# A change to a kernel

A Trainium2 kernel in Tile. Each change is traced through the code before it is run; then its result is given, and at the end why.

## The reference

~~~python
import jax, jax.numpy as jnp
from jax import lax
import numpy as np
D_MODEL = 1024
BATCH = 1
SEQ = 1024
DEPTH = 2
CHUNK = 64
N_A_LAYERS = DEPTH // 2
N_B_LAYERS = DEPTH - N_A_LAYERS
GMLP_BLOCK = 128
GMLP_WIDTH = D_MODEL
GMLP_GROUPS = 8
GMLP_GROUP_DIM = GMLP_WIDTH // GMLP_GROUPS
N_HEADS = 16
HEAD_DIM = D_MODEL // N_HEADS
LEFT_CHUNKS = 8
BAND = (LEFT_CHUNKS + 1) * CHUNK
PAD = LEFT_CHUNKS * CHUNK
REL_CLIP = 128
REL_SIZE = 2 * REL_CLIP + 1
D_FF = ((8 * D_MODEL // 3 + 127) // 128) * 128
CONV_WIDTH = 3
EPS = 1e-6
NEG_INF = -1e30
kernel_name = "hybrid_gmlp_chunkattn_yoco_convffn"
def rmsnorm(x, g):
    xf = x.astype(jnp.float32)
    y = xf * lax.rsqrt(jnp.mean(xf * xf, axis=-1, keepdims=True) + EPS)
    return (y * g.astype(jnp.float32)).astype(x.dtype)
def gmlp_mixer(h, w_in, v_norm_g, w_s, b_s, w_out):
    B, S, _ = h.shape
    z = jax.nn.gelu(h @ w_in)
    u, v = jnp.split(z, 2, axis=-1)
    v = rmsnorm(v, v_norm_g)
    pos_chunk = jnp.arange(GMLP_BLOCK) // CHUNK
    mask = pos_chunk[:, None] >= pos_chunk[None, :]
    w = jnp.where(mask[None], w_s, 0)
    v = v.reshape(B, S // GMLP_BLOCK, GMLP_BLOCK, GMLP_GROUPS, GMLP_GROUP_DIM)
    s = jnp.einsum('gij,bnjgc->bnigc', w, v) + b_s.T[None, None, :, :, None]
    out = u * s.reshape(B, S, GMLP_WIDTH)
    return out @ w_out
def chunk_attention(h, k, v, w_q, rel_bias, w_o):
    B, S, _ = h.shape
    nc = S // CHUNK
    scale = HEAD_DIM ** -0.5
    q = (h @ w_q).reshape(B, nc, CHUNK, N_HEADS, HEAD_DIM) * scale
    qc = jnp.moveaxis(q, 1, 0)
    kp = jnp.pad(k, ((0, 0), (PAD, 0), (0, 0), (0, 0)))
    vp = jnp.pad(v, ((0, 0), (PAD, 0), (0, 0), (0, 0)))
    qi = jnp.arange(CHUNK)[:, None]
    kj = jnp.arange(BAND)[None, :]
    rel_idx = jnp.clip(qi - kj + PAD, -REL_CLIP, REL_CLIP) + REL_CLIP
    bias = rel_bias[:, rel_idx].astype(jnp.float32)
    def one_chunk(args):
        c, qb = args
        start = c * CHUNK
        kb = lax.dynamic_slice_in_dim(kp, start, BAND, axis=1)
        vb = lax.dynamic_slice_in_dim(vp, start, BAND, axis=1)
        sc = jnp.einsum('bqhd,bkhd->bhqk', qb, kb).astype(jnp.float32) + bias
        valid = (start - PAD + jnp.arange(BAND)) >= 0
        sc = jnp.where(valid[None, None, None, :], sc, NEG_INF)
        p = jax.nn.softmax(sc, axis=-1).astype(vb.dtype)
        return jnp.einsum('bhqk,bkhd->bqhd', p, vb)
    o = lax.map(one_chunk, (jnp.arange(nc), qc))
    o = jnp.moveaxis(o, 0, 1).reshape(B, S, N_HEADS * HEAD_DIM)
    return o @ w_o
def conv_ffn(h, w_in, conv_w, conv_b, w_down):
    a = h @ w_in
    C = a.shape[-1]
    a = lax.conv_general_dilated(
        a, conv_w[:, None, :].astype(a.dtype), window_strides=(1,),
        padding=[(CONV_WIDTH - 1, 0)], dimension_numbers=('NWC', 'WIO', 'NWC'),
        feature_group_count=C) + conv_b
    up, gate = jnp.split(a, 2, axis=-1)
    return (jax.nn.silu(gate) * up) @ w_down
def setup_inputs(seed: int = 0) -> dict:
    key = jax.random.key(seed)
    ks = jax.random.split(key, 20)
    nrm = lambda k, shape, s: jax.random.normal(k, shape, jnp.float32) * s
    gain = lambda k, shape: 1.0 + nrm(k, shape, 0.02)
    HD = N_HEADS * HEAD_DIM
    return {
        "x": nrm(ks[0], (BATCH, SEQ, D_MODEL), 1.0),
        "a_norm_g": gain(ks[1], (N_A_LAYERS, D_MODEL)),
        "a_w_in": nrm(ks[2], (N_A_LAYERS, D_MODEL, 2 * GMLP_WIDTH), D_MODEL ** -0.5),
        "a_v_norm_g": gain(ks[3], (N_A_LAYERS, GMLP_WIDTH)),
        "a_w_s": nrm(ks[4], (N_A_LAYERS, GMLP_GROUPS, GMLP_BLOCK, GMLP_BLOCK), GMLP_BLOCK ** -0.5),
        "a_b_s": 1.0 + nrm(ks[5], (N_A_LAYERS, GMLP_GROUPS, GMLP_BLOCK), 0.01),
        "a_w_out": nrm(ks[6], (N_A_LAYERS, GMLP_WIDTH, D_MODEL), GMLP_WIDTH ** -0.5),
        "kv_norm_g": gain(ks[7], (D_MODEL,)),
        "w_kv": nrm(ks[8], (D_MODEL, 2 * HD), D_MODEL ** -0.5),
        "b_norm_g": gain(ks[9], (N_B_LAYERS, D_MODEL)),
        "b_w_q": nrm(ks[10], (N_B_LAYERS, D_MODEL, HD), D_MODEL ** -0.5),
        "b_rel_bias": nrm(ks[11], (N_B_LAYERS, N_HEADS, REL_SIZE), 0.5),
        "b_w_o": nrm(ks[12], (N_B_LAYERS, HD, D_MODEL), HD ** -0.5),
        "f_norm_g": gain(ks[13], (DEPTH, D_MODEL)),
        "f_w_in": nrm(ks[14], (DEPTH, D_MODEL, 2 * D_FF), D_MODEL ** -0.5),
        "f_conv_w": nrm(ks[15], (DEPTH, CONV_WIDTH, 2 * D_FF), CONV_WIDTH ** -0.5),
        "f_conv_b": nrm(ks[16], (DEPTH, 2 * D_FF), 0.01),
        "f_w_down": nrm(ks[17], (DEPTH, D_FF, D_MODEL), D_FF ** -0.5),
        "final_norm_g": gain(ks[18], (D_MODEL,)),
    }
def reference(x, a_norm_g, a_w_in, a_v_norm_g, a_w_s, a_b_s, a_w_out,
              kv_norm_g, w_kv, b_norm_g, b_w_q, b_rel_bias, b_w_o,
              f_norm_g, f_w_in, f_conv_w, f_conv_b, f_w_down, final_norm_g):
    B, S, _ = x.shape
    h = x
    k_shared = v_shared = None
    for l in range(DEPTH):
        if l < N_A_LAYERS:
            h = h + gmlp_mixer(rmsnorm(h, a_norm_g[l]), a_w_in[l], a_v_norm_g[l],
                               a_w_s[l], a_b_s[l], a_w_out[l])
        else:
            if l == N_A_LAYERS:
                kv = rmsnorm(h, kv_norm_g) @ w_kv
                k_shared, v_shared = jnp.split(kv, 2, axis=-1)
                k_shared = k_shared.reshape(B, S, N_HEADS, HEAD_DIM)
                v_shared = v_shared.reshape(B, S, N_HEADS, HEAD_DIM)
            j = l - N_A_LAYERS
            h = h + chunk_attention(rmsnorm(h, b_norm_g[j]), k_shared, v_shared,
                                    b_w_q[j], b_rel_bias[j], b_w_o[j])
        h = h + conv_ffn(rmsnorm(h, f_norm_g[l]), f_w_in[l], f_conv_w[l],
                         f_conv_b[l], f_w_down[l])
    return rmsnorm(h, final_norm_g)
_drawn_inputs = setup_inputs
def setup_inputs(seed=0):
    import zlib
    import numpy as np
    out = dict(_drawn_inputs(seed))
    spreads = {}
    factors = {'a_norm_g': 2.825,
     'a_v_norm_g': 6.2,
     'a_b_s': 8.0,
     'kv_norm_g': 8.0,
     'b_norm_g': 8.0,
     'f_norm_g': 3.267,
     'f_conv_b': 6.822,
     'final_norm_g': 8.412,
     'b_rel_bias': 3.492}
    for name, (base, spread) in spreads.items():
        noise = np.random.default_rng([zlib.crc32(name.encode()), seed]).standard_normal(out[name].shape)
        drawn = base * np.exp(spread * noise) if base else spread * noise
        out[name] = __import__('jax').numpy.asarray(drawn.astype(out[name].dtype))
    for name, factor in factors.items():
        out[name] = (out[name] * factor).astype(out[name].dtype)
    return out
~~~

## The kernel

This version passes the check below. Parts that the changes do not touch are left out, as marked.

~~~python
from contextlib import ExitStack
from itertools import cycle
import numpy as np
import concourse.bass as bass
import concourse.tile as tile
from concourse import mybir
from concourse._compat import with_exitstack
F32 = mybir.dt.float32
F32R = mybir.dt.float32r
AF = mybir.ActivationFunctionType
ALU = mybir.AluOpType
AX = mybir.AxisListType
PSUM = bass.MemoryType.PSUM
DRAM = bass.MemoryType.DRAM
P = 128
T = 1024
D = 1024
H = 512
KD = D // P
NB = T // P
FF = 2816
NF = FF // P
NP = NF // 2
NH = 16
START = 58
LAG = 2
EPS = 1e-6
NEG = -1e30
C_AG, C_VG, C_KVG, C_BG, C_FG = 0, 8, 16, 24, 32
C_CW = 48
C_CB = C_CW + 2 * 3 * 2 * NF
C_B256 = C_CB + 2 * 2 * NF
C_N = C_B256 + NH
def f32(ap):
    return ap.bitcast(F32)
@with_exitstack
def trunk(ctx: ExitStack, tc: tile.TileContext, x, a_win, a_wv, a_wst, a_bs, a_wout, w_kv, w_q, w_o,
          f_win, f_wdown, bias, cst, consts, fgain, out):
    nc = tc.nc
    V, S, G = nc.vector, nc.scalar, nc.gpsimd
# ... lines 41 to 43 left out
    def tick(n=H):
        clock[0] += max(n / 2400, 0.107) + 0.0025
        if inside[0]:
            return
        inside[0] = True
        while pending and pending[0][0] <= clock[0]:
            pending.pop(0)[2]()
        inside[0] = False
    def put_off(us, fn):
        pending.append((clock[0] + us, len(pending), fn))
        pending.sort(key=lambda e: e[0])
    def catch_up():
        while pending:
            pending.pop(0)[2]()
    cp = ctx.enter_context(tc.tile_pool(name="cp", bufs=1))
    yp = ctx.enter_context(tc.tile_pool(name="yp", bufs=16))
    wp = ctx.enter_context(tc.tile_pool(name="wp", bufs=4))
    dp = ctx.enter_context(tc.tile_pool(name="dp", bufs=1, space=DRAM))
    psum = {}
    def open_psum(n, bufs, small=4):
        psum["ctx"], psum["n"] = ExitStack(), n
        psum["a"] = psum["ctx"].enter_context(tc.tile_pool(name="pj", bufs=bufs, space=PSUM, reuse_waits="tile"))
        open_small(small)
    def open_small(bufs=4):
        psum["s"] = psum["ctx"].enter_context(tc.tile_pool(name="sm", bufs=bufs, space=PSUM, reuse_waits="tile"))
    raws = {}
    def open_raw(bufs):
        raws["ctx"] = ExitStack()
        raws["p"] = raws["ctx"].enter_context(tc.tile_pool(name="wr", bufs=bufs, reuse_waits="tile"))
    def new_raw(shape, name="raw"):
        return raws["p"].tile(shape, F32, tag="raw", name=name)
    def open_places():
        psum["ctx"], psum["turn"] = ExitStack(), ExitStack()
        psum["up"], psum["gate"] = [None] * 2, [None] * 2
        for i, ctx, side in ((0, "ctx", "right"), (1, "turn", "left")):
            pool = psum[ctx].enter_context(tc.tile_pool(name=f"pl{i}", bufs=1, space=PSUM, side=side, reuse_waits="tile"))
            for n in ("up", "gate"):
                psum[n][i] = pool.tile([P, T], F32, tag=n, name=n)
        psum["banks"] = cycle([psum["gate"][1][:, hs] for hs in halves])
    def close_psum():
        psum["ctx"].close()
    def psA(name):
        return psum["a"].tile([P, psum["n"]], F32, tag="ps", name=name)
    def psS(name):
        if "banks" in psum:
            return next(psum["banks"])
        return psum["s"].tile([P, H], F32, tag="ps", name=name)
    cc = cp.tile([P, C_N], F32, name="cc")
    ident = cp.tile([P, P], F32, name="ident")
    ones = cp.tile([P, P], F32, name="ones")
    mhalf = cp.tile([P, NB], F32, name="mhalf")
# ... lines 95 to 98 left out
    def col(c):
        return cc[:, c:c + 1]
    def split(hi, lo, src, eng=V):
        behind[S] = S.copy(hi, src)
        return eng.tensor_tensor(lo, src, f32(hi), op=ALU.subtract)
    class Halves:
        def __init__(self, tiles):
            self.tiles = [t.rearrange("p (k c) -> p k c", c=P) for t in tiles]
        def __getitem__(self, i):
            return self.tiles[i[1] // 4][i[0], i[1] % 4, i[2]]
    def new_w():
        return wp.tile([P, H], F32R, tag="whi", name="whi"), wp.tile([P, H], F32R, tag="wlo", name="wlo")
    def load_w(src, gain=None, pool=None, new=None, lo=None):
# ... lines 112 to 116 left out
        if pool:
            w = tuple(pool.tile([P, T], F32R, tag=n, name=n).rearrange("p (k c) -> p k c", c=P) for n in ("whi", "wlo"))
# ... lines 119 to 124 left out
    def proj(ps, w, xs):
        for _ in products(ps, w, xs, range(KD), KD - 1):
            pass
# ... lines 128 to 143 left out
    halves = [slice(0, H), slice(H, T)]
    def rstd_of(sums, n, pool):
        v = pool.tile([P, NB], F32, tag="st", name="st")
        r = pool.tile([P, NB], F32, tag="st", name="st")
        behind["mean"] = V.tensor_scalar(v[:, :n], sums, 1.0 / D, EPS, op0=ALU.mult, op1=ALU.add)
        behind[G] = G.tensor_tensor(r[:, :n], v[:, :n], mhalf[:, :n], op=ALU.pow)
        return r
    def spread(r, pool):
        dg = pool.tile([P, 4, P], F32, tag="f", name="dg")
        V.tensor_tensor(dg, ident.unsqueeze(1).broadcast_to([P, 4, P]),
                        r[:, 0:4].unsqueeze(2).broadcast_to([P, 4, P]), op=ALU.mult)
        bc = psS("bc")
        nc.tensor.matmul(bc, ones, dg.rearrange("p a b -> p (a b)"), start=True, stop=True)
        return bc
    accs = [2]
    def square_sum(acc, h, m, pool, cs=slice(0, H), apart=False):
        if m < 2:
            acc.append(pool.tile([P, H], F32, tag="acc", name="acc", bufs=accs[0]))
            S.activation(acc[m], h, AF.Square)
            return
        sq = pool.tile([P, H], F32, tag="f", name="sq")
# ... lines 165 to 173 left out
    def rstd_rows(acc, pool, then, cs=slice(0, H)):
        pt = psS("pm")
        sums = [acc[0][:, cs], *([acc[1][:, cs]] if len(acc) > 2 and cs.start else []), *acc[2:]]
        n = (cs.stop - cs.start) // P
        for k, a in enumerate(sums):
            for i in range(n):
                nc.tensor.matmul(pt[:, i:i + 1], a[:, i * P:(i + 1) * P], ones[:, 0:1], start=k == i == 0,
                                 stop=k == len(sums) - 1, skip_group_check=True)
                tick(0)
        then(rstd_of(pt[:, :n], n, pool))
    def new_y():
        return yp.tile([P, H], F32R, tag="yh", name="yh"), yp.tile([P, H], F32R, tag="yl", name="yl")
    def norm_tile(h, bc, k, gain, pool):
        y = pool.tile([P, H], F32, tag="f", name="y")
        if gain is None:
            V.tensor_tensor(y, h, bc, op=ALU.mult)
        else:
            V.scalar_tensor_tensor(y, h, col(gain + k), bc, op0=ALU.mult, op1=ALU.mult)
        yh, yl = new_y()
        lo = split(yh, yl, y, V if k % 2 else G)
        if k == KD - 1:
            behind[V] = lo
        return yh, yl
    class Row:
        def __init__(self, parts):
            self.parts = parts
        def __getitem__(self, i):
            t = i[1].start // H
            return self.parts[t][i[0], i[1].start - t * H:i[1].stop - t * H]
    def new_h(pool):
        q = {jt: pool.tile([P, 4, H], F32, name="h%d%d" % jt) for jt in ((0, 1), (1, 0), (1, 1), (0, 0))}
        return q, [Row([q[k // 4, t][:, k % 4, :] for t in range(2)]) for k in range(KD)]
    def norm(h, acc, t, gain, ys):
        def scale(r):
            bc = spread(r, npl)
            def tile_k(k):
                ys[t][k] = norm_tile(h[k][:, halves[t]], bc, k, gain, npl)
            for k in range(KD):
                put_off(0.9 * k, lambda k=k: tile_k(k))
        put_off(8.5, lambda: rstd_rows(acc, npl, lambda r: put_off(2.9 if t else 6.0, lambda: scale(r))))
    LEFT = {1: "A11", 2: "A12", 3: "S4", 4: "A22", 5: "S1", 6: "S2", 7: "S3"}
    RIGHT = {1: "B11", 2: "B21", 3: "B22", 4: "T4", 5: "T1", 6: "T2", 7: "T3"}
    tpool, late = {}, []
    def new_x():
        return {n: [None] * 4 for n in ("B12", *RIGHT.values())}
    def new_t():
        return tuple(tpool["p"].tile([P, H], F32R, tag=n, name=n) for n in ("th", "tl"))
    def norm_first(h, acc, gain, X):
        def scale(r):
            bc = spread(r, npl)
            def tile_k(k):
                y = h[k][:, halves[0]]
                V.scalar_tensor_tensor(y, y, col(gain + k), bc, op0=ALU.mult, op1=ALU.mult)
                X["B21" if k >= 4 else "B11"][k % 4] = b = new_y()
                split(*b, y, V if k % 2 else G)
            for k in range(KD):
                put_off(0.9 * k, lambda k=k: tile_k(k))
        put_off(4.0, lambda: rstd_rows(acc, npl, lambda r: put_off(6.0, lambda: scale(r))))
# ... lines 232 to 234 left out
            def ys_of(k):
                return [[h[i][:, hs] for hs in halves] for i in (k, k + 4)]
            def part(n, k, new, y, eng=V):
                X[n][k] = b = new()
                split(*b, y, eng)
            def row(work, parts):
                for k, fn in enumerate(work):
                    fn(k)
                    if k:
                        parts(k - 1)
                parts(len(work) - 1)
            def scaled(k):
                y = h[k][:, halves[1]]
                V.scalar_tensor_tensor(y, y, col(gain + k), bc, op0=ALU.mult, op1=ALU.mult)
            def t1(k):
                (y11, y12), _ = ys_of(k)
                V.tensor_tensor(y11, y12, y11, op=ALU.subtract)
            def t2(k):
                (y11, y12), (y21, y22) = ys_of(k)
                V.tensor_tensor(y12, y22, y12, op=ALU.subtract)
                V.tensor_tensor(y22, y22, y11, op=ALU.subtract)
                G.tensor_tensor(y21, y21, y22, op=ALU.subtract)
# ... lines 257 to 264 left out
    def product(ps, w, xs, first):
        wh, wl = (a.rearrange("p (k c) -> p k c", c=P) for a in w)
        for k in range(4):
            while xs[k] is None:
                pending.pop(0)[2]()
            nc.tensor.matmul(ps, wh[:, k, :], xs[k][0], start=first and k == 0, stop=False, skip_group_check=True)
            tick()
            nc.tensor.matmul(ps, wl[:, k, :], xs[k][0], start=False, stop=False, skip_group_check=True)
            tick()
        for k in range(4):
            nc.tensor.matmul(ps, wh[:, k, :], xs[k][1], start=False, stop=k == 3, skip_group_check=True)
            tick()
    def block_sum(A, n, new, eng):
        if n not in A:
            a, b, op = {"S1": ("A21", "A22", ALU.add), "S2": ("S1", "A11", ALU.subtract),
                        "S3": ("A11", "A21", ALU.subtract), "S4": ("A12", "S2", ALU.subtract)}[n]
            a, b = block_sum(A, a, new, eng), block_sum(A, b, new, eng)
            A[n] = new()
            eng.tensor_tensor(A[n], a, b, op=op)
        return A[n]
    h_ctx = ExitStack()
    hp = h_ctx.enter_context(tc.tile_pool(name="hp", bufs=1, side="right", reuse_waits="tile"))
    npool_ctx = ExitStack()
    npl = npool_ctx.enter_context(tc.tile_pool(name="npl", bufs=3, side="right", reuse_waits="tile"))
    h_all, h = new_h(hp)
    hsave = [dp.tile([KD, P, T], F32, name=f"hsave{i}") for i in range(3)]
    open_psum(H, 4)
    open_raw(3)
    X = new_x()
    with tc.tile_pool(name="a1", bufs=1, reuse_waits="tile") as a1, \
            tc.tile_pool(name="a2", bufs=2, reuse_waits="tile") as a2, \
            tc.tile_pool(name="a8", bufs=8, reuse_waits="tile") as a8:
        ws = a1.tile([P, KD, 2 * P], F32R, name="ws")
        bsb = a1.tile([P, KD, P], F32, name="bsb")
        def load_x(t):
            st = a2.tile([P, 4], F32, tag="xst", name="xst")
            st2 = a2.tile([P, 4, 2], F32, tag="xst2", name="xst2")
            xs = [[a8.tile([P, H], F32, tag="x", name="xt") for j in range(2)] for i in range(4)]
            def load(i, j):
                return nc.sync.dma_start(xs[i][j], x[t * H + i * P:t * H + (i + 1) * P, halves[j]])
            def transpose(k, ps):
                for i in range(4):
                    nc.tensor.transpose(ps[:, i * P:(i + 1) * P], xs[i][k // 4][:, (k % 4) * P:(k % 4 + 1) * P], ident)
                    tick(0)
                (V.tensor_copy if k % 2 else S.copy)(h[k][:, halves[t]], ps)
            def transpose_block(i, j, ps, copy):
                for k in range(4):
                    nc.tensor.transpose(ps[:, k * P:(k + 1) * P], xs[i][j][:, k * P:(k + 1) * P], ident)
                    tick(0)
                copy(h_all[j, t][:, :, i * P:(i + 1) * P], ps.rearrange("p (k c) -> p k c", c=P))
            def part(k, c0=0, c1=H):
                hk = h[k][:, t * H + c0:t * H + c1]
                if ys[t][k] is None:
                    ys[t][k] = new_y()
                yh, yl = (y[:, c0:c1] for y in ys[t][k])
                hi = S.activation(yh, hk, AF.Copy, scale=col(C_AG + k))
                V.scalar_tensor_tensor(yl, hk, col(C_AG + k), f32(yh), op0=ALU.mult, op1=ALU.subtract)
                return hi
            def stats():
                for i in range(4):
                    for j in range(2):
                        junk = npl.tile([P, H], F32, tag="f", name="sq")
                        S.activation(junk, xs[i][j], AF.Square, accum_out=st2[:, i, j:j + 1])
                V.tensor_reduce(st, st2, axis=AX.X, op=ALU.add)
                return rstd_of(st, 4, npl)
            return load, transpose, transpose_block, part, stats
        def first_rstd(r):
            rb = a2.tile([P, H], F32, tag="rb", name="rb")
            S.copy(rb, spread(r, npl))
            return rb
        class Columns:
            def __init__(self, c):
                self.cs, self.w, self.raw = halves[c], [None] * KD, {}
            def load(self, k, raw=None):
                raw = new_raw([P, 2, H]) if raw is None else raw
                nc.sync.dma_start(raw, a_wv[k * P:(k + 2) * P, self.cs].rearrange("(j p) c -> p j c", p=P))
                self.raw[k], self.raw[k + 1] = raw[:, 0, :], raw[:, 1, :]
            def split(self, k, w=None):
                self.w[k] = w or new_y()
                split(*self.w[k], self.raw[k])
            def early(self, k):
                self.load(k)
                for j in range(2):
                    self.split(k + j, new_w())
        def by_tile(ps, lhs, rhs):
            for k in range(KD):
                while rhs(k) is None:
                    pending.pop(0)[2]()
                (ah, al), (bh, bl) = lhs(k), rhs(k)
                for i, (a, b) in enumerate(((ah, bh), (ah, bl), (al, bh))):
                    nc.tensor.matmul(ps, a, b, start=k == i == 0, stop=k == KD - 1 and i == 2)
                    tick()
        def gate(t, r, rb, cols, between):
            vst = a2.tile([P, 4, 2], F32, tag="vst", name="vst")
            vms = a2.tile([P, 4], F32, tag="vms", name="vms")
            vs, vr = [None] * 2, []
            for c in range(2):
                vs[c] = a2.tile([P, 4, H], F32, tag="v", name="v")
                for n in range(4):
# ... lines 364 to 377 left out
                    junk = npl.tile([P, H], F32, tag="f", name="sq")
# ... lines 379 to 382 left out
            def spatial(g, u):
                vn = npl.tile([P, H], F32, tag="f", name="vn")
                G.tensor_tensor(vn.rearrange("p (n c) -> p n c", c=P), vs[g // 4][:, :, g % 4 * P:(g % 4 + 1) * P],
                                vr[0][:, 0:4].unsqueeze(2).broadcast_to([P, 4, P]), op=ALU.mult)
                vh = a2.tile([P, H], F32R, tag="vh", name="vh")
                vl = a2.tile([P, H], F32R, tag="vl", name="vl")
                split(vh, vl, vn)
                put_off(1.5 + 1.5 * (g == 0), lambda: mix(g, u, vh, vl))
            def mix(g, u, vh, vl):
                s = a2.tile([P, H], F32, tag="s", name="s")
# ... lines 393 to 405 left out
                gh = yp.tile([P, H], F32R, tag="yh", name="gh")
                gl = yp.tile([P, H], F32R, tag="yl", name="gl")
                split(gh, gl, s, G)
                gs[g] = (gh, gl)
            for g in range(KD):
# ... lines 411 to 413 left out
                u = a2.tile([P, H], F32, tag="u", name="u")
# ... lines 415 to 438 left out
        with tc.manual_schedule(engines={mybir.EngineType.Activation, mybir.EngineType.DVE}):
# ... lines 440 to 450 left out
            for k in (2, 4, 6):
                cols[0].load(k, None if k < 6 else a2.tile([P, 4, H], F32, tag="v", name="raw")[:, 0:2, :])
# ... lines 453 to 457 left out
        def load_ws():
            wsf = new_raw([P, KD, P], "wsf")
            nc.sync.dma_start(wsf, a_wst)
            with tc.issue_after(loaded.ins):
                nc.sync.dma_start(bsb, a_bs.partition_broadcast(P))
            G.memset(wsf[64:P, :, 0:64], 0.0)
            split(ws[:, :, 0:P], ws[:, :, P:], wsf)
        def rest(c, n):
            if c == n == 0:
                def block(i):
                    for j in range(2):
                        transpose_block(i, j, psS("xT"), V.tensor_copy if j else S.copy)
                    for k in range(KD):
                        hi = part(k, i * P, (i + 1) * P)
                    if i == 3:
                        with tc.issue_after(hi.ins):
                            rs.append(stats())
                for i in range(1, 4):
                    put_off(1.5 * i, lambda i=i: block(i))
            if (c, n) == (1, 0):
                load_ws()
            if (c, n) == (1, 1):
                rb0.append(first_rstd(rs[0]))
        gs = gate(0, lambda: rs[0], rb0, cols, rest)
        load, transpose, _, part, stats = load_x(1)
        for j in range(2):
            for i in range(4):
                load(i, j)
        catch_up()
        rs.append(stats())
        for k in range(KD):
            put_off(2.0 * k, lambda k=k: (transpose(k, psS("xT")), part(k)))
        put_off(16, lambda: rb1.append(first_rstd(rs[1])))
        cols = [Columns(c) for c in range(2)]
        def room():
            cols[0].early(0)
            for k in (2, 4, 6):
                cols[0].load(k)
                for j in range(2):
                    put_off(0.65 * (k + j - 1), lambda k=k + j: cols[0].split(k))
        acc = out_a(0, gs, room)
        catch_up()
        gs = gate(1, lambda: rs[1], rb1, cols, lambda c, n: None)
        catch_up()
        norm_first(h, acc, C_FG, X)
        acc = out_a(1, gs)
# ... lines 504 to 506 left out
    def ffn(l, X):
        gs = {n: dp.tile([P, NP, H], F32, name=f"g{n}{l}") for n in RIGHT.values()}
        ds = {f"S{i}": dp.tile([P, NP, H], F32, name=f"dS{i}{l}") for i in range(1, 5)}
# ... lines 510 to 512 left out
        tpool["p"] = left.enter_context(tc.tile_pool(name=f"tp{l}", bufs=12, reuse_waits="tile"))
        f = {"a": left.enter_context(tc.tile_pool(name=f"fa{l}", bufs=4, reuse_waits="tile"))}
        right = ExitStack()
        rings = {n: cycle([h_all[jt][:, k:k + w, :].rearrange("p k c -> p (k c)") for k in range(0, 4, w)])
                 for n, jt, w in (("s", (0, 0), 1), ("t", (1, 1), 1), ("ds", (1, 0), 1), ("d", (0, 1), 2))}
        def open_right():
            catch_up()
            npool_ctx.close()
            f["S"] = right.enter_context(tc.tile_pool(name=f"fS{l}", bufs=4, side="right", reuse_waits="tile"))
# ... lines 522 to 527 left out
        for j in range(3, NF):
            steps += [(j - (p == 4), p, None) for p in (1, 4, 5, 6, 2, 7, 3)]
        steps.append((NF - 1, 4, None))
        blocks, ready, due = {}, [], []
        state = [{"ps": [psum[n][j % 2] for n in ("up", "gate")], "a": [None, None]} for j in range(NF)]
        def load(j):
            raw = [new_raw([P, KD, P]) for _ in range(2)]
            for i in range(2):
                behind["load"] = nc.sync.dma_start(raw[i], f_win[l, i * NF + j])
            flat = [r.rearrange("p k c -> p (k c)") for r in raw]
            blocks[j] = {f"A{i + 1}{k + 1}": flat[i][:, halves[k]] for i in range(2) for k in range(2)}
        def make():
            n = len(ready)
            j, p, x = steps[n]
            if n in shared:
                ready.append(ready[shared[n]])
                return
            if j not in blocks:
                load(j)
                if j > 2 and j % 2:
                    due.append(j // 2 - 1)
                if j == NF - 1:
                    due.append(j // 2)
            src = block_sum(blocks[j], p if x else LEFT[p], lambda: f["S"].tile([P, H], F32, tag="S", name="S"), V)
            w = new_w()
            split(*w, src)
            ready.append(w)
        def keep(ps):
            s = next(rings["s"])
            behind["s"] = S.copy(s, ps)
            return s
        def conv(j, part):
            src, c = state[j]["ps"][part], part * NF + j
            cw = C_CW + (l * 3) * 2 * NF + c
            state[j]["a"][part] = a = f["a"].tile([P, T], F32, tag="a", name="a")
            S.activation(a, src, AF.Identity, bias=col(C_CB + l * 2 * NF + c), scale=col(cw + 2 * 2 * NF))
            for d in (1, 2):
                V.scalar_tensor_tensor(a[:, d:], src[:, :T - d], col(cw + (2 - d) * 2 * NF), a[:, d:],
                                       op0=ALU.mult, op1=ALU.add)
        def gated(j):
# ... lines 568 to 574 left out
            B = {"B11": b11, "B21": b21, "B22": b22}
# ... lines 576 to 578 left out
            for n, b in B.items():
                nc.sync.dma_start(gs[n][:, q, :], b)
        def down_sums(q):
            rows = [next(rings["d"]) for _ in range(2)]
            with tc.issue_after(behind["load"].ins):
                for i in range(2):
                    nc.sync.dma_start(rows[i], f_wdown[l, (2 * q + i) * P:(2 * q + i + 1) * P, :])
            A = {f"A{n + 1}{k + 1}": rows[k][:, halves[n]] for n in range(2) for k in range(2)}
            for n in ds:
                nc.sync.dma_start(ds[n][:, q, :], block_sum(A, n, lambda: next(rings["ds"]), G))
        for n, (j, p, x) in enumerate(steps):
            if n == plain - 3:
                open_right()
            while len(ready) < min(n + 4, len(steps)) and (len(ready) <= plain or n >= plain - 3):
                make()
            st = state[j]
# ... lines 595 to 606 left out
            ready[n] = True
            while due and not late:
                down_sums(due.pop(0))
            (u1, u2), (g1, g2) = ([ps[:, hs] for hs in halves] for ps in st["ps"])
            product({1: u1, 2: u1, 3: u2, 4: g1, 5: u2, 6: g2, 7: g2}[p], w, X[RIGHT[p]], p in (1, 5))
# ... lines 612 to 615 left out
            elif p == 6:
                st["s2"] = keep(g2)
            if late and p in (1, 5, 6):
                with tc.issue_after(behind["s"].ins):
                    for _ in range(2):
# ... lines 621 to 633 left out
    def down(l, gs, ds, hold, after):
        wd = f_wdown[l].rearrange("(q e p) c -> p q e c", e=2, p=P)
        with tc.tile_pool(name=f"dx{l}", bufs=4, reuse_waits="tile") as dx, \
                tc.tile_pool(name=f"du{l}", bufs=2, side="right", reuse_waits="tile") as du, ExitStack() as entry:
# ... lines 638 to 640 left out
            ready, raw, sets = [], {}, [0]
            end = 4 if l else 1
            def load(p, q):
                n = min(2, NP - q)
                g, d = (dx.tile([P, 2, H], F32, tag="raw", name="raw") if (sets[0] % 4 >= 2) != (sets[0] >= 20) else new_raw([P, 2, H])
                        for _ in range(2))
                sets[0] += 1
                src = {1: wd[:, q:q + n, 0, halves[0]], 2: wd[:, q:q + n, 1, halves[0]],
                       4: wd[:, q:q + n, 1, halves[1]]}
                with tc.issue_after(behind["down"].ins) if sets[0] > 1 else ExitStack():
                    nc.sync.dma_start(d[:, :n, :], src[p] if p in src else ds[LEFT[p]][:, q:q + n, :])
                    behind["down"] = nc.sync.dma_start(g[:, :n, :], gs[RIGHT[p]][:, q:q + n, :])
                for i in range(n):
                    raw[p, q + i] = d[:, i, :], g[:, i, :]
            def make():
# ... lines 656 to 660 left out
                if l and len(ready) == len(steps) - 1:
                    w = tuple(du.tile([P, H], F32R, tag=n, name=n, bufs=1) for n in ("wlh", "wll"))
# ... lines 663 to 671 left out
            def whole(p, m, ps, cs=slice(0, H), sums=None):
                (h11, h12), (h21, h22) = ([h[i][:, hs] for hs in halves] for i in (m, m + 4))
                if p == 1:
                    s1[m] = du.tile([P, H], F32, tag="s1", name="s1", bufs=4)
                    S.copy(s1[m], ps)
                    return
                if p in (6, 7):
                    u = du.tile([P, H], F32, tag="u", name="u")
# ... lines 680 to 689 left out
            for n, (p, q) in enumerate(steps):
# ... lines 691 to 699 left out
                if n > len(steps) - end:
                    continue
                def tiles(m, todo, cs=slice(0, H)):
                    ps, ms = bank[b][m], slice(m * P, (m + 1) * P)
                    for k in todo:
                        q = steps[k][1]
                        (wh, wl), (xh, xl) = ready[k]
                        for i, (w, x) in enumerate(((wh, xh), (wl, xh), (wh, xl))):
                            nc.tensor.matmul(ps[:, cs], w[:, ms], x[:, cs], start=q == i == 0 and p in (1, 6, 5, 4),
                                             stop=q == NP - 1 and i == 2, skip_group_check=True)
                            tick(cs.stop - cs.start)
                    return ps
# ... lines 712 to 733 left out
    def open_h(l):
        nonlocal h_ctx, h_all, h
        h_ctx = ExitStack()
        hp = h_ctx.enter_context(tc.tile_pool(name="hb", bufs=1, side="right", reuse_waits="tile"))
        h_all, h = new_h(hp)
        open_n(l)
    def open_n(l):
        nonlocal npool_ctx, npl
        npool_ctx = ExitStack()
        npl = npool_ctx.enter_context(tc.tile_pool(name=f"nd{l}", bufs=3, side="right", reuse_waits="tile"))
# ... lines 744 to 750 left out
    osave = dp.tile([2, KD, P, T], F32, name="osave")
    rows = [(slice(0, 64), slice(64, P)), (slice(64, P), slice(0, 64))]
    def weights(p, what, pool=None):
        return load_w(w_q[p] if what == "q" else w_kv[p + (KD if what == "v" else 0)],
                      C_BG if what == "q" else C_KVG, pool)
    bt_ctx, b0_ctx = ExitStack(), ExitStack()
    bt = bt_ctx.enter_context(tc.tile_pool(name="bt", bufs=2, reuse_waits="tile"))
    b0 = b0_ctx.enter_context(tc.tile_pool(name="b0", bufs=1, reuse_waits="tile"))
    QE, QS, KM, KS = ([b0.tile([P, T], F32R, name=f"{n}0")] for n in ("qe", "qs", "km", "ks"))
    def constant_rows(c, places):
        oth = rows[c][1]
        for tl, off in ((QE[c], P), (KM[c], P + T)):
            for hs in halves:
                e = places()
                nc.sync.dma_start(e[oth], consts[oth, off + hs.start:off + hs.stop])
                S.copy(tl[oth, hs], e[oth])
    parts = {}
    def operand(p, what, w, t):
        hs = halves[t]
        if t == 0:
            if what == "v":
                parts[p, what] = [b1.tile([P, NB, 64], F32R, tag=f"v{n}", name=f"v{n}") for n in ("hi", "lo")]
            else:
                parts[p, what] = [bt.tile([P, T], F32R, tag=f"t{n}", name=f"t{n}") for n in ("hi", "lo")]
# ... lines 775 to 786 left out
        else:
            vT = b2.tile([P, H], F32, tag="vT", name="vT")
            S.copy(vT, ps)
            put_off(1.2, lambda: transpose_v(vT, t, hi, lo))
    def stage(hd, cs=slice(0, T)):
        p, c = divmod(hd, 2)
        own, oth = rows[c]
        q, k = parts[p, "q"], parts[p, "k"]
        if cs.start == 0:
            G.memset(f32(QE[c][own.stop % P:own.stop % P + 1, :]), 0.0)
        for dst, src in ((KM[c][own], k[0]), (QE[c][own], q[0]), (QS[c][own], q[0]), (QS[c][oth], q[1]),
                         (KS[c][own], k[1]), (KS[c][oth], k[0])):
            nc.sync.dma_start(f32(dst[:, cs]), f32(src[own, cs]))
    def first(what, t):
        for _ in operand(0, what, None, t):
            pass
    wv_ctx = ExitStack()
    wv = wv_ctx.enter_context(tc.tile_pool(name="wv", bufs=1, reuse_waits="tile"))
# ... lines 805 to 809 left out
    constant_rows(0, lambda: wv.tile([P, H], F32, tag="e", name="e", bufs=4))
# ... lines 811 to 826 left out
    LAST = KD - 1
    os_ = [[None] * KD, [None] * KD]
    def psO(name):
        return psum["a"].tile([P, H], F32, tag="po", name=name)
    def psP(name):
        return psum["a"].tile([P, H], F32, tag="pr", name=name)
    def load_o(k, t):
        os_[t][k] = oh, ol = new_y()
        nc.sync.dma_start(f32(oh), osave[0, k, :, halves[t]])
        behind["o"] = nc.sync.dma_start(f32(ol), osave[1, k, :, halves[t]])
    hr = []
    with tc.tile_pool(name="b1", bufs=1, reuse_waits="tile") as b1, \
            tc.tile_pool(name="b2", bufs=2, reuse_waits="tile") as b2, \
            tc.tile_pool(name="b3", bufs=3, reuse_waits="tile") as b3:
        for place, n in ((QE, "qe"), (QS, "qs"), (KM, "km"), (KS, "ks")):
            place.append(b1.tile([P, T], F32R, name=f"{n}1"))
        VH, VL = ([b1.tile([P, NB, P], F32R, name=f"{n}{c}") for c in range(2)] for n in ("vh", "vl"))
        constant_rows(1, lambda: b2.tile([P, H], F32, tag="o", name="e"))
# ... lines 845 to 848 left out
        def heads():
            order = [(p, what) for p in range(1, KD) for what in ("q", "k", "v")]
            w = weights(*order[0])
            for n, (p, what) in enumerate(order):
                nw = weights(*order[n + 1]) if n + 1 < len(order) else None
                for t in range(2):
                    yield from operand(p, what, w, t)
                w = nw
        def transpose_v(vT, t, hi, lo):
            pt = psS("vtr")
            for i in range(4):
                nc.tensor.transpose(pt[:, i * P:(i + 1) * P], vT[:, i * P:(i + 1) * P], ident)
            ns = slice(t * 4, t * 4 + 4)
            ptv = pt.rearrange("p (n c) -> p n c", c=P)
            for c, vh, vl in ((0, VH[0][:, ns, 0:64], VL[0][:, ns, 0:64]), (1, hi[:, ns, :], lo[:, ns, :])):
                src = ptv[:, :, rows[c][0]]
                S.copy(vh, src)
                V.tensor_tensor(vl, src, f32(vh), op=ALU.subtract)
        def stage_v(p):
            for dst, src in zip((VH[1], VL[1]), parts[p, "v"]):
                nc.sync.dma_start(f32(dst[:, :, 64:P]), f32(src))
        class Max:
            def __init__(self, hd):
                self.hd, self.c = hd, hd % 2
                self.bt = b2.tile([P, 512], F32, tag="bias", name="bias")
                nc.sync.dma_start(self.bt, bias[hd])
                self.ma = b2.tile([P, NB], F32, tag="ma", name="ma")
                self.mb = b2.tile([P, NB], F32, tag="mb", name="mb")
            def block(self, b):
# ... lines 878 to 884 left out
                junk = b1.tile([P, 2 * P], F32, tag="junk", name="junk")
# ... lines 886 to 892 left out
                if b == NB - 1:
                    V.scalar_tensor_tensor(mb[:, 2:], ma[:, 2:], col(C_B256 + self.hd), mb[:, 2:], op0=ALU.add, op1=ALU.max)
            def row(self):
                row = 64 if self.c == 0 else 0
                ps = psS("mr")
                nc.tensor.transpose(ps[0:NB, 0:P], self.mb, ident)
                tick(0)
                mr = b2.tile([NB, P], F32R, tag="mr", name="mr")
                S.copy(mr, ps[0:NB, 0:P])
                nc.sync.dma_start(f32(QE[self.c][row:row + 1, :]), f32(mr))
        marks = [None] * 3
        class Head:
            def __init__(self, hd, bt, done):
                self.hd, self.c, self.bt, self.done = hd, hd % 2, bt, done
                self.po = [None, None]
                self.p = {}
            def score(self, kb):
                c, bt = self.c, self.bt
                nq = min(5, NB - kb)
                n2 = min(2, nq)
                ks = slice(kb * P, (kb + 1) * P)
                q0 = kb * P
                pf = b3.tile([P, 5 * P], F32, tag="p", name="p")
                n2 *= P
                n = nq * P
                def product(a, b):
                    ps = psS("st")[:, :b - a]
                    cols = slice(q0 + a, q0 + b)
                    nc.tensor.matmul(ps, KM[c][:, ks], QE[c][:, cols], start=True, stop=False)
                    tick(b - a)
                    nc.tensor.matmul(ps, KS[c][:, ks], QS[c][:, cols], start=False, stop=True)
                    tick(b - a)
                    return ps
                near = product(0, n if nq <= 4 else n2)
                marks[0] = V.tensor_tensor(pf[:, :n2], near[:, :n2], bt[:, :n2], op=ALU.add)
                S.activation(pf[:, :n2], pf[:, :n2], AF.Exp)
                if nq > 2:
                    far = near[:, n2:] if nq <= 4 else product(n2, n)
                    S.activation(pf[:, n2:n], far, AF.Exp, bias=col(C_B256 + self.hd))
                ph = b3.tile([P, 5 * P], F32R, tag="ph", name="ph")
                pl = b3.tile([P, 5 * P], F32R, tag="pl", name="pl")
                marks[1] = S.copy(ph[:, :n], pf[:, :n])
                marks[2] = G.tensor_tensor(pl[:, :n], pf[:, :n], f32(ph[:, :n]), op=ALU.subtract)
                self.p[kb] = (ph, pl)
# ... lines 937 to 956 left out
        class Pair:
            def __init__(self, p):
                self.p = p
                self.o, self.den = [None, None], [None, None]
            def done(self, c, t, po):
                own, oth = rows[c]
                if c == 0:
                    self.o[t] = b2.tile([P, H], F32, tag="o", name="o")
                    self.den[t] = b2.tile([P, H], F32, tag="den", name="den")
# ... lines 966 to 969 left out
                o, den, p = self.o[t], self.den[t], self.p
                if p == LAST:
                    os_[t][p] = oh, ol = new_y()
                else:
                    oh, ol = (b1.tile([P, H], F32R, tag=n, name=n) for n in ("oh", "ol"))
                def piece(i):
                    cs = slice(i * P, (i + 1) * P)
                    with tc.issue_after(marks[0].ins):
                        V.reciprocal(den[:, cs], den[:, cs])
                    V.tensor_tensor(o[:, cs], o[:, cs], den[:, cs], op=ALU.mult)
                    if i == 3:
                        split(oh, ol, o)
                        if p < LAST:
                            nc.sync.dma_start(osave[0, p, :, halves[t]], f32(oh))
                            nc.sync.dma_start(osave[1, p, :, halves[t]], f32(ol))
                for i in range(4):
                    put_off(0 if p == LAST else (5.0 if t == 0 else 20.0 if p < LAST - 1 else 0.5) + 2.0 * i, lambda i=i: piece(i))
        for t in range(2):
            first("v", t)
        catch_up()
        close_psum()
        open_psum(H, 2)
        mx = Max(0)
        for b in range(NB):
            put_off(4.0 + 0.8 * b, lambda b=b: mx.block(b))
        put_off(11.2, mx.row)
        fill = heads()
        early = 0
        while pending or early < START:
            next(fill)
            early += 1
        def output(todo):
            for m, load, bank in todo:
                w = load()
                ps = bank("wo")
                yield from products(ps, w, os_[0], range(LAST), None)
                outs.append((m, w, ps))
        outs, head, waiting, ws = [], None, [], {}
        loads = [0, 2, 8, 10, 11, 12]
        mid, end = {2: (0,), 3: (2,), 4: (4,), 5: (6,)}, {2: (1,), 3: (3,), 4: (5,), 5: (7,)}
        for s in range(NH * NB):
            hd, i = divmod(s, NB)
            p, c = divmod(hd, 2)
            if i == 0:
                if c == 0:
                    pair = Pair(p)
                head = Head(hd, mx.bt, pair.done)
                mx = None
            n = 11 if s % 16 < 9 else 7
            if s % 16 == 9:
                n = 144 - 9 * 11 - 6 * 7
            if p == 0:
                n = (144 - early) * (s + 1) // 16 - (144 - early) * s // 16
            if p == LAST:
                if c == i == 0:
                    for _ in fill:
                        pass
                    catch_up()
                n = 5
                if c == 0 and i == LAG:
                    for k in range(LAST):
                        load_o(k, 0)
                    todo = [(m, lambda m=m: ws.pop(m), psP if m < 2 else psS) for m in range(6)]
                    fill = output(todo[:3])
                if s - LAST * 2 * NB in loads:
                    m = loads.index(s - LAST * 2 * NB)
                    with ExitStack() as after:
                        for ins in marks:
                            after.enter_context(tc.issue_after(ins.ins))
                        ws[m] = load_w(w_o[m]) if m < 2 else load_w(w_o[m], new=new_y, lo=G)
            if s == NH * NB - 6:
                for i2 in range(4):
                    place = f32(bt.tile([P, T], F32R, tag=("thi", "tlo")[i2 % 2], name="hr"))
                    for j in range(2):
                        hr.append(place[:, halves[j]])
                        with tc.issue_after(behind["o"].ins):
                            nc.sync.dma_start(hr[-1], hsave[1][2 * i2 + j, :, halves[0]])
            head.score(i)
            waiting.append((head, i))
            if i == c and hd + 1 < NH:
                stage(hd + 1)
            if i == LAG and c == 0:
                stage_v(p)
            for _ in range(n // 2):
                next(fill, None)
            if hd + 1 < NH:
                if i == 1:
                    mx = Max(hd + 1)
                for b in mid.get(i, ()):
                    mx.block(b)
                if i == 6:
                    put_off(0.5, mx.row)
            if len(waiting) > LAG:
                h0, b = waiting.pop(0)
                h0.value(b)
            for _ in range(n - n // 2):
                next(fill, None)
            if mx:
                for b in end.get(i, ()):
                    mx.block(b)
        for _ in fill:
            pass
        fill = output(todo[3:])
        for h0, b in waiting:
            for _ in range(14):
                next(fill)
            h0.value(b)
        for _ in fill:
            pass
        catch_up()
    b0_ctx.close()
    open_h("b")
    X = new_x()
    with tc.tile_pool(name="wo", bufs=KD - 2, reuse_waits="tile") as wop:
        ws = [w for _, w, _ in outs] + [load_w(w_o[m], pool=wop) for m in range(6, KD)]
        for t in range(2):
            acc = []
            for m in range(KD):
                if t == 0 and m < len(outs):
                    ps = outs[m][2]
                    for _ in products(ps, ws[m], os_[0], [LAST], LAST):
                        pass
                    if m == 5:
                        for k in range(LAST):
                            load_o(k, 1)
                        ws[2:6] = [load_w(w_o[i], pool=wop, lo=G) for i in range(2, 6)]
                        for k in range(KD):
                            nc.sync.dma_start(h[k][:, halves[1]], hsave[1][k, :, halves[1]])
                else:
                    ps = psP("wo")
                    proj(ps, ws[m], os_[t])
                V.tensor_tensor(h[m][:, halves[t]], ps, h[m][:, halves[1]] if t else hr[m], op=ALU.add)
                nc.sync.dma_start(hsave[2][m, :, halves[t]], h[m][:, halves[t]])
                square_sum(acc, h[m][:, halves[t]], m, npl)
            (norm_second if t else norm_first)(h, acc, C_FG + KD, X)
# ... lines 1105 to 1108 left out
    def back(n, i, j):
        ps = psS("fin")
        c0 = n * H + i * P
        for k in range(4):
            nc.tensor.transpose(ps[:, k * P:(k + 1) * P], h[4 * j + k][:, c0:c0 + P], ident)
            tick(0)
        return ps
    def store(n, i, j, o, queue=nc.sync):
        queue.dma_start(out[n * H + i * P:n * H + (i + 1) * P, halves[j]], o)
    def new_o():
        return yp.tile([P, H], F32, tag="yh", name="o")
    gained = []
    def final(n, acc, cs=slice(0, H)):
        if not fg:
            for j in range(2):
                fg.append(yp.tile([P, H], F32, tag="yl", name="fg"))
                nc.scalar.dma_start(fg[j], fgain[halves[j]].partition_broadcast(P))
        i0, blocks = cs.start // P, range(cs.start // P, cs.stop // P)
        def rows(r, i, j):
            ps, o = back(n, i, j), new_o()
            with tc.issue_after(behind["h"].ins):
                V.scalar_tensor_tensor(o, ps, r[:, i - i0:i - i0 + 1], fg[j], op0=ALU.mult, op1=ALU.mult)
            store(n, i, j, o)
        def gain(i):
            ps = back(1, i, 1)
            gained.append(new_o())
            V.tensor_tensor(gained[i], ps, fg[1], op=ALU.mult)
        def scaled(r):
            for i in blocks:
                S.mul(gained[i], gained[i], r[:, i - i0:i - i0 + 1])
                store(1, i, 1, gained[i], nc.scalar if i0 else nc.sync)
                put_off(4.0, lambda i=i: rows(r, i, 0))
        if n:
            put_off(1.6 if i0 else 2.6, lambda: rstd_rows(acc, npl, scaled, cs))
        else:
            put_off(8.5, lambda: rstd_rows(acc, npl, lambda r: [
# ... lines 1145 to 1154 left out
def _pack(w):
    return w.reshape(KD, P, -1, P).transpose(2, 1, 0, 3)
def _cols(v):
    return v.reshape(-1, P).T
# ... lines 1159 to 1171 left out
def _bias(rb):
    i, j = np.arange(P)[:, None], np.arange(2 * P)[None, :]
    clip = lambda d: np.clip(d, -128, 128) + 128
    return np.concatenate([rb[:, clip(j - i)], rb[:, clip(i + P - j)]], axis=2)
# ... lines 1176 to 1199 left out
def kernel(**inputs):
# ... lines 1201 to 1204 left out
    for name, a in arrays_of(inputs).items():
        a = np.ascontiguousarray(a)
        arrays[f"in_{name}"] = a
        args.append(nc.dram_tensor(f"in_{name}", a.shape, mybir.dt.from_np(a.dtype), kind="ExternalInput").ap())
    args.append(nc.dram_tensor("out_0", (T, D), F32, kind="ExternalOutput").ap())
# ... lines 1210 to 1214 left out
~~~

## The check

Each version is built for the chip and then run in the instruction-level simulator with its race detector on. The run must end, and the outputs must be finite and agree with the reference within bounds. A version can fail by a data race, a semaphore race, a deadlock, NaN or inf, wrong values, a read of memory that it has not written, or a refusal by the build. The simulator fills memory that was never written with NaN and refuses most reads of bytes that still belong to an earlier tile. Tile gives a tile its slot at its first write; tiles of one tag take their slots in the order in which the code first writes them, while other ready work may be reordered; a deadlock over slots is found when the kernel is built.

## Change 1, to the kernel above

~~~diff
--- before.py
+++ after.py
@@ -1,5 +1,5 @@
 from contextlib import ExitStack
-from itertools import cycle
+from itertools import chain, cycle
 import numpy as np
 import concourse.bass as bass
 import concourse.tile as tile
@@ -544,10 +544,10 @@
                 return
             if j not in blocks:
                 load(j)
-                if j > 2 and j % 2:
-                    due.append(j // 2 - 1)
+                if j > 2 and j % 2 == 0:
+                    due.append(j // 2 - 2)
                 if j == NF - 1:
-                    due.append(j // 2)
+                    due.extend((j // 2 - 1, j // 2))
             src = block_sum(blocks[j], p if x else LEFT[p], lambda: f["S"].tile([P, H], F32, tag="S", name="S"), V)
             w = new_w()
             split(*w, src)
@@ -980,10 +980,12 @@
                     if i == 3:
                         split(oh, ol, o)
                         if p < LAST:
-                            nc.sync.dma_start(osave[0, p, :, halves[t]], f32(oh))
-                            nc.sync.dma_start(osave[1, p, :, halves[t]], f32(ol))
+                            put_off(2.5 if p < LAST - 1 else 0, store)
+                def store():
+                    nc.sync.dma_start(osave[0, p, :, halves[t]], f32(oh))
+                    nc.sync.dma_start(osave[1, p, :, halves[t]], f32(ol))
                 for i in range(4):
-                    put_off(0 if p == LAST else (5.0 if t == 0 else 20.0 if p < LAST - 1 else 0.5) + 2.0 * i, lambda i=i: piece(i))
+                    put_off(0 if p == LAST else (5.0 if t == 0 else 22.0 if p < LAST - 1 else 0.5) + (1.2 if t else 2.0) * i, lambda i=i: piece(i))
         for t in range(2):
             first("v", t)
         catch_up()
@@ -1006,7 +1008,7 @@
                 outs.append((m, w, ps))
         outs, head, waiting, ws = [], None, [], {}
         loads = [0, 2, 8, 10, 11, 12]
-        mid, end = {2: (0,), 3: (2,), 4: (4,), 5: (6,)}, {2: (1,), 3: (3,), 4: (5,), 5: (7,)}
+        mid, end = {2: (1,), 3: (3,), 4: (5,), 5: (7,)}, {1: (0,), 2: (2,), 3: (4,), 4: (6,)}
         for s in range(NH * NB):
             hd, i = divmod(s, NB)
             p, c = divmod(hd, 2)
@@ -1015,22 +1017,18 @@
                     pair = Pair(p)
                 head = Head(hd, mx.bt, pair.done)
                 mx = None
-            n = 11 if s % 16 < 9 else 7
-            if s % 16 == 9:
-                n = 144 - 9 * 11 - 6 * 7
+            n = (6 if c else 12) + (1 - 2 * c if i == 0 else 0)
+            if p == LAST - 1 and c:
+                n = 6 if i < 4 else 3
             if p == 0:
                 n = (144 - early) * (s + 1) // 16 - (144 - early) * s // 16
             if p == LAST:
-                if c == i == 0:
-                    for _ in fill:
-                        pass
-                    catch_up()
                 n = 5
-                if c == 0 and i == LAG:
+                if c == 0 and i == LAG + 1:
                     for k in range(LAST):
                         load_o(k, 0)
                     todo = [(m, lambda m=m: ws.pop(m), psP if m < 2 else psS) for m in range(6)]
-                    fill = output(todo[:3])
+                    fill = chain(fill, output(todo[:3]))
                 if s - LAST * 2 * NB in loads:
                     m = loads.index(s - LAST * 2 * NB)
                     with ExitStack() as after:
@@ -1046,9 +1044,9 @@
                             nc.sync.dma_start(hr[-1], hsave[1][2 * i2 + j, :, halves[0]])
             head.score(i)
             waiting.append((head, i))
-            if i == c and hd + 1 < NH:
+            if i == 0 and hd + 1 < NH:
                 stage(hd + 1)
-            if i == LAG and c == 0:
+            if i == (LAG if p < LAST else 5) and c == 0:
                 stage_v(p)
             for _ in range(n // 2):
                 next(fill, None)
~~~

### Trace

**Step 1. The hunks in order.**
- Import: `chain` joins `cycle`.
- `make()` in `ffn`: when `due` gets its pair indices. Touches `rings["d"]`, `rings["ds"]`, DRAM tiles `ds[n][:, q, :]`.
- `done`: the two `osave` stores move from `piece(3)` into `store`, 2.5 us later for p < 6, 0 for p = 6. The t = 1 delays become 22.0 + 1.2i or 0.5 + 1.2i. Tags `oh`, `ol`, `o`, `den`.
- `mid`/`end`: when `mx.block(b)` runs. Reads QE/KM, writes `ma`, `mb`.
- The main loop: new `n`. The drain of `fill` and the `catch_up()` at p == LAST go. `load_o(k, 0)` moves from i = 2 to i = 3, and `fill` becomes a chain.
- `stage(hd + 1)` at i = 0 always; `stage_v(7)` at i = 5.

**Step 2. Are all down pairs still made exactly once?** Even j of 4, 6, ..., 20 gives `j // 2 - 2` = 0, 1, ..., 8. At j = 21, `due.extend((9, 10))` follows. That is 0..10, so 11 entries for NP = 11. The rows are consumed by `while due and not late: down_sums(due.pop(0))` as before, in ascending q. Pair q needs only `f_wdown`, so nothing has to exist earlier. Closed.

**Step 3. Does `stage(hd + 1)` at i = 0 find q and k complete?** One pair's fill is 3 operands × 2 halves × 24 products = 144, which agrees with the old literal 144. For c = 0 the new counts are 13 + 7·12 = 97. The code after the 96th yield (the end of k, half 1) runs on call 97, so the `stage` at c = 1, i = 0 comes just after it. For c = 1: 5 + 7·6 = 47, and 97 + 47 = 144. For p = 0, with `early` ≥ 58, the calls before s = 8 are at least 58 + 43 = 101. Closed by the count of 97; it has no spare call.

**Step 4. Does `stage` at i = 0 overwrite a place still used?** It writes QE, KM, QS and KS of the other parity. Their last reader is `score(7)` of head hd − 1, traced one iteration before; `Max(hd + 1)` starts at i = 1. A waiting `value` reads only `self.p` and V. No conflict.

**Step 5. The Max blocks.** i = 1: 0. i = 2: 1, then 2. i = 3: 3, 4. i = 4: 5, 6. i = 5: 7. All eight run, block 7 last, and `put_off(0.5, mx.row)` follows at i = 6. `mx = Max(hd + 1)` at i = 1 precedes `end[1]`. Sound.

**Step 6. V for pair 7.** Pair 6 gets 97 + 4·6 + 4·3 = 133 calls, so 11 yields of v, half 1, remain. In pair 7 they go 5 at i = 0, 5 at i = 1, one at i = 2, and the next call at i = 2 ends the generator and queues `transpose_v` by 1.2 us. Iterations 3 and 4 each tick well over 1 us, so the transpose precedes `stage_v(7)` at i = 5. `value(4)` of head 14, the first reader of blocks 4..7 in `VH[0]`, is at i = 6. Head 13's last read of `VH[1]` is `value(7)` at head 14, i = 1. Closed.

**Step 7. Weight slots.** `load_w(w_o[1])` is traced at offset 2, before the 11th remaining matmul of v's weights. `wp` has 4 slots per tag; if a weight takes two of each (part of `load_w` is left out), w_o[1] wants v's slots. That matmul depends on nothing of w_o[1], so it can run first and release them. `ws.pop(0)` happens at i = 3, `ws.pop(1)` about four iterations later, ws[2] after 42 calls at about i = 11. All come after their loads. No cycle is shown.

**Step 8. `oh`/`ol` reuse by the delayed stores.** For p < 6, t = 0 stores at 11 + 2.5 = 13.5 us after value(3) of c = 1. The t = 1 split comes 25.6 us after value(7). The order of writer and store in the trace stays write, store, write. Closed.

**Step 9. Who writes `osave[:, 6, :, half 0]` before `load_o(6, 0)`?** The old code called `catch_up()` at head 14, i = 0, which forced every pending `piece`. That line is gone. `load_o(k, 0)` for k = 0..6 now runs at head 14, i = 3, before `score(3)`. Half 0 of pair 6 is complete after key block 3, so `done(1, 0, po)` belongs to head 13, `value(3)`, at i = 5 (LAG = 2). Its `piece(3)` waits 5.0 + 2.0·3 = 11.0 us on the tick clock; only then does `put_off(0, store)` run.

**Step 10. The clock between them.** A tick is 0.2158 at 512 columns, 0.1625 at 384, 0.1095 at 256 or less. `value` and `block` are partly left out; three products in `value` and one pass of scores in `block` are taken.
- Head 13, i = 5 remainder: 2 fills 0.43, and at most three 512 products of half 1, 0.65.
- i = 6: score 0.22, fills 0.65, value(4) 0.65, row 0.11: 1.62.
- i = 7: score 0.22, fills 0.65, value(5) 0.49: 1.35.
- Head 14, i = 0: score 0.54, 5 fills 1.08, value(6) 0.33: 1.95.
- i = 1: 1.95 and block(0) 0.11: 2.06.
- i = 2: score 0.54, the single fill left 0.22, value(0) 0.98, blocks 1 and 2 about 0.27: 2.01.

The sum is about 9.4 to 10.1 us, below 11.0. Doubling the Max products adds only about 0.5. `transpose_v` prints no tick.

**Step 11. Consequence.** Pieces 0, 1 and 2 (5, 7, 9 us) have run, but `piece(3)` and `store` have not when `load_o(6, 0)` is traced. The load then precedes the only write of that slice of `osave`. Dependencies follow trace order, so the later store is ordered after the read and cannot feed it. The Trainium skill says a DMA that reads an earlier DMA's data must wait for its completion semaphore; here no earlier DMA exists to wait for. The bytes are DRAM never written, NaN in the simulator, bound for `os_[0][6]` and the w_o products.

**Step 12. Half 1.** Its loads come after the closing `catch_up()`, with all stores traced. Closed.

**Step 13. Forecast.** The other changes close by their counts. The removed `catch_up()` leaves `load_o(6, 0)` about 1 us ahead of its store by the printed ticks. The margin rests partly on the left-out lines of `value` and `block`. The expected failure is a read of never-written DRAM, which would next appear as NaN.

Verdict before the run: it reads memory that it has not written, or goes out of bounds (chance of passing: 42 in 100).

### Result

The version produced NaN or inf.

~~~text
NonfiniteError: osave_8146 has 65536 nan elements, 100%
~~~

## Trying a fix

Steps 9 to 11 found this fault. The 65536 NaN elements of `osave_8146`, 100%, equal one 128 × 512 slice, the size each DMA in `load_o(6, 0)` reads. A repair must trace both pair-6 stores earlier; shortening their delay keeps the removed drain away.

~~~diff
--- before.py
+++ after.py
@@ -986,5 +986,5 @@
                     nc.sync.dma_start(osave[1, p, :, halves[t]], f32(ol))
                 for i in range(4):
-                    put_off(0 if p == LAST else (5.0 if t == 0 else 22.0 if p < LAST - 1 else 0.5) + (1.2 if t else 2.0) * i, lambda i=i: piece(i))
+                    put_off(0 if p == LAST else (0.5 if p == LAST - 1 else 22.0 if t else 5.0) + (1.2 if t or p == LAST - 1 else 2.0) * i, lambda i=i: piece(i))
         for t in range(2):
             first("v", t)
~~~

Pair 6's `piece(3)` falls due 0.5 + 3.6 = 4.1 us after `done`. The printed score and fill ticks from head 13, i = 6 to head 14, i = 2 alone give about 5.7 us, so both stores precede `load_o(6, 0)`. Half 1 splits after half 0 stores, so the single `oh` and `ol` slots stay in order. The build already passed; a changed schedule or a fault hidden behind the NaN is the remaining risk, and it looks small. Chance of passing: 85 in 100.

The patched version passed the check.

The pass confirms that storing pair 6's half 0 sooner removes the NaN, and that no second fault showed; the patched version was not run on a chip. The patch cures the fault for this program and keeps the drain removed. It gives up the later, wider-spaced `piece` calls of that half. The order still rests on 4.1 us of build-time clock against about 5.7, and no added line enforces it. The fill ticks in that 5.7 are not printed: it takes one 512-column tick for each call of `fill`, and the lines of `products` and `operand` that tick are left out. Tracing the stores earlier was also not the only repair: moving `load_o(6, 0)` after them in the trace would serve too.

## Why change 1 failed

The deciding rule comes from the code and the message: in Tile the trace order fixes who writes before a read, and the simulator fills memory that was never written with NaN. Before the change, `catch_up()` at `p == LAST` ran every pending `piece` before the loads were traced. A chip would be harmed too: the load would fetch stale DRAM into `os_[0][6]` and the w_o products (not run).

The trace in hindsight. The forecast named the right cause. Steps 9 to 11 decided it, with 11.0 us against a window recounted as 10.07, or 9.42 without the 0.65 of half 1 products. Step 13 expected unwritten DRAM that would next appear as NaN; the check reported the NaN directly. Step 10 rested on left-out lines of `value` and `block`, and for its fill ticks on those of `products` and `operand`; step 9 rested on those of the caller of `done`. The failure at 11.0 us and the pass at 4.1 us agree with that window but do not fix its exact length. Step 7 rested on left-out lines of `load_w`; the patched version keeps those loads and builds, so no slot deadlock follows. Steps 2 to 6 and 12 hold, and the patched version keeps their lines.

To carry over. When a flush of deferred work such as `catch_up()` is removed, add up the put-off delays of every pending write against the clock ticked before the first read of its bytes, in trace order, for the last producer especially.
